# A change to a kernel

A Trainium2 kernel in raw Bass. Each change is traced through the code before it is run; then its result is given, and at the end why.

## The inputs

From the reference program:

~~~python
D_MODEL = 1024
BATCH = 1
SEQ = 256
DEPTH = 2
N_MIXERS = 2
HEAD_DIM = 64
N_HEADS = D_MODEL // HEAD_DIM
N_RWKV = (DEPTH + 1) // 2
N_MOBA = DEPTH // 2
DECAY_LORA = max(32, int(round(1.8 * D_MODEL ** 0.5 / 32)) * 32)
AAA_LORA = max(32, int(round(1.8 * D_MODEL ** 0.5 / 32)) * 32)
GATE_LORA = max(32, int(round(0.6 * D_MODEL ** 0.8 / 32)) * 32)
GN_EPS = HEAD_DIM * 1e-5
MOBA_BLOCK = 256
MOBA_TOPK = 3
Q_CHUNK = 128
ROPE_THETA = 10000.0
D_FF = -(-8 * D_MODEL // (3 * 256)) * 256
ALPHA = (2 * DEPTH) ** 0.25
BETA = (8 * DEPTH) ** -0.25
LN_EPS = 1e-5
DEPTH_2 = 1
N_MEM = 256
D_MIX = D_MODEL
ML_HEADS = 4
ML_DH = D_MIX // 2 // ML_HEADS
ML_W = ML_HEADS * ML_DH
ML_CHUNK = 64
CONV_W = 4
FX_HEADS = 8
FX_DH = (D_MIX - ML_W) // FX_HEADS
FX_W = FX_HEADS * FX_DH
Q_BLOCK = 128
X_HEADS = 4
X_DH = D_MODEL // X_HEADS
D_FF_2 = 4 * D_MODEL
EPS = 1e-6
IN_SIZES = (2 * ML_W, ML_W, ML_W, ML_HEADS, ML_HEADS, FX_W, FX_W, FX_W, FX_HEADS)
def setup_inputs(seed=0):
    out = dict(first_inputs(seed))
    for name, value in second_inputs(seed + 1).items():
        if name != "x":
            out[name + "_2"] = value
    return out
def setup_inputs(seed=0):
    import zlib
    import numpy as np
    out = dict(_drawn_inputs(seed))
    spreads = {}
    factors = {'rwkv_w1': 7.351,
     'rwkv_w2': 7.217,
     'rwkv_a0': 5.047,
     'rwkv_k_k': 7.266,
     'rwkv_k_a': 4.284,
     'rwkv_gn_g': 4.895,
     'rwkv_gn_b': 7.794,
     'ml_conv_b_2': 8.0,
     'ml_b_i_2': 64.0,
     'ml_b_f_2': 31.176,
     'fx_b_f_2': 26.648,
     'ln_x_2': 5.053,
     'ln_mem_2': 3.577}
    for name, (base, spread) in spreads.items():
        noise = np.random.default_rng([zlib.crc32(name.encode()), seed]).standard_normal(out[name].shape)
        drawn = base * np.exp(spread * noise) if base else spread * noise
        out[name] = __import__('jax').numpy.asarray(drawn.astype(out[name].dtype))
    for name, factor in factors.items():
        out[name] = (out[name] * factor).astype(out[name].dtype)
    return out
~~~

## The kernel

This version passes the check below. Parts that the changes do not touch are left out, as marked.

~~~python
from contextlib import ExitStack
import numpy as np
import concourse.bass as bass
from concourse import mybir
F32 = mybir.dt.float32
F32R = mybir.dt.float32r
ALU = mybir.AluOpType
ACT = mybir.ActivationFunctionType
AX_X = mybir.AxisListType.X
P = 128
T = 256
TT = T // P
C = 1024
KT = C // P
HD = 64
# ... lines 16 to 127 left out
def build(nc, d, out, upto=99):
    plan, first = weight_plan()
    n_slabs = len(plan)
    with ExitStack() as ctx:
        def sb(name, shape, dt=F32, where=None):
            return (where or ctx).enter_context(nc.sbuf_tensor(name, shape, dt))
        def sem(name):
            return ctx.enter_context(nc.semaphore(name))
        ps = ctx.enter_context(nc.psum_tensor("ps", [P, 8, 512], F32))
# ... lines 137 to 140 left out
        mix_hi = sb("mix_hi", [P, KT, T], F32R)
# ... lines 142 to 157 left out
        with ExitStack() as a_rw:
# ... lines 159 to 168 left out
            with ExitStack() as a:
                rx_hi = sb("rx_hi", [P, KT, T], F32R, a)
                rx_lo = sb("rx_lo", [P, KT, T], F32R, a)
                xt = sb("xt", [P, KT, T], where=a)
                xx = sb("xx", [P, KT, T], where=a)
                mixed = sb("mixed", [P, 2, KT, T], where=a)
# ... lines 175 to 209 left out
        x_fm = sb("x_fm", [P, KT, T], where=a_m)
# ... lines 211 to 214 left out
        gate_w = sb("gate_w", [P, KT, 16], where=a_m)
# ... lines 216 to 230 left out
        with ExitStack() as a:
# ... lines 232 to 247 left out
            ml_y = x_fm[:, 0:4, :].rearrange("p a (b c) -> p (a b) c", c=P)
            ml_sq = x_fm[:, 4:8, :].rearrange("p a (b c) -> p (a b) c", c=P)
# ... lines 250 to 253 left out
            cr_o = sb("cr_o", [P, 2, T], where=a)
            zero_m = sb("zero_m", [P, T], where=a)
        raw_loaded = [sem(f"raw_loaded{i}") for i in range(RAW)]
        hi_done, lo_dve, lo_pool, slab_done = sem("hi_done"), sem("lo_dve"), sem("lo_pool"), sem("slab_done")
        dve_step, act_step, pool_step = sem("dve_step"), sem("act_step"), sem("pool_step")
        consts_loaded, par_loaded, x_loaded, xt_loaded = (
            sem("consts_loaded"), sem("par_loaded"), sem("x_loaded"), sem("xt_loaded"))
        lora1_loaded, lora2_loaded, lora2_used = sem("lora1_loaded"), sem("lora2_loaded"), sem("lora2_used")
        out_stored = sem("out_stored")
        eps_set = sem("eps_set")
        def lo_engine(i):
            return ("dve", i // 2 + 1) if i % 2 == 0 else ("pool", i // 2 + 1)
        def wait_slab(pe, i):
# ... lines 267 to 271 left out
        pe_step = sem("pe_step")
        HEADS = [0, 2, 1, 3]
        mixed_ready = sem("mixed_ready")
        mix_hi_done, mix_lo_done = sem("mix_hi_done"), sem("mix_lo_done")
        lora1_mm, lora1_out = sem("lora1_mm"), sem("lora1_out")
        proj_taken = sem("proj_taken")
        aux_ready, aux_taken = sem("aux_ready"), sem("aux_taken")
        kk2_ready, rkr_ready, cum_ready, exp_done, prep_ready = (
            sem(n) for n in ("kk2_ready", "rkr_ready", "cum_ready", "exp_done", "prep_ready"))
        inv_ready = [sem(f"inv_ready{t}") for t in range(TT)]
        inv_taken = [sem(f"inv_taken{t}") for t in range(TT)]
        nt_taken = [sem(f"nt_taken{t}") for t in range(TT)]
        yvar_ready, ysd_ready, y_ready, rwkv_lo_done = (
            sem(n) for n in ("yvar_ready", "ysd_ready", "y_ready", "rwkv_lo_done"))
        bonus_ready = sem("bonus_ready")
        gate_lora_loaded, cprev_ready, kmod_ready, kk_ready, a_ready, ymean_ready, ysq_ready, yrs_ready = (
            sem(n) for n in ("gate_lora_loaded", "cprev_ready", "kmod_ready", "kk_ready", "a_ready", "ymean_ready",
# ... lines 289 to 304 left out
        stat_ready, sd_ready, xn_ready, tr_ready, xfm_ready, xhi_ready, xlo_ready, xtm_ready = (
            sem(n) for n in ("stat_ready", "sd_ready", "xn_ready", "tr_ready", "xfm_ready", "xhi_ready",
                             "xlo_ready", "xtm_ready"))
        gain_loaded = sem("gain_loaded")
        ffn_act, ffn_taken, hid_hi_done, hid_ready = (
            sem(n) for n in ("ffn_act", "ffn_taken", "hid_hi_done", "hid_ready"))
        p_taken = sem("p_taken")
        late_loaded = sem("late_loaded")
        rot_ready, rope_done, scores_ready, masked_ready, exp_ready, p_ready, pt_ready, pt_taken = (
            sem(n) for n in ("rot_ready", "rope_done", "scores_ready", "masked_ready", "exp_ready", "p_ready",
                             "pt_ready", "pt_taken"))
        o_ready, o_taken, o_lo_done = sem("o_ready"), sem("o_taken"), sem("o_lo_done")
        conv_ready, silu_ready, gate_mm, gate_abs, gate_ln, gate_rows, gate_tr, gate_cols, em_ready = (
            sem(n) for n in ("conv_ready", "silu_ready", "gate_mm", "gate_abs", "gate_ln", "gate_rows", "gate_tr",
                             "gate_cols", "em_ready"))
        row_ready, row_taken, w_ready, ml_var, ml_sd, ml_ready, ml_tr, ml_fm = (
            sem(n) for n in ("row_ready", "row_taken", "w_ready", "ml_var", "ml_sd", "ml_ready", "ml_tr", "ml_fm"))
        half_done = sem("half_done")
        rstd_ready, xn0_ready, xn_act, xn_dve = sem("rstd_ready"), sem("xn0_ready"), sem("xn_act"), sem("xn_dve")
        mem_loaded, final_ready = sem("mem_loaded"), sem("final_ready")
# ... lines 325 to 337 left out
        P_FIRST = {"qkv": 0, "ml_qk": 12, "ml_v": 16, "ml_o": 18, "fx_qk": 20, "fx_v": 24, "x_k": 26, "x_v": 30, "x_q": 34}
        def memory_slab(n):
            return first["x_k"] + n
# ... lines 341 to 351 left out
            def link(ins):
                count[0] += 1
                ins.then_inc(s, 1)
                eng.wait_ge(s, count[0])
# ... lines 356 to 358 left out
        def _(sp):
            def load_wa(g):
                for dst, src in ((w2, d["w2"]), (a2, d["a2"])):
                    sp.dma_start(dst[:, :], src[:, 256 * g:256 * g + 256]).then_inc(lora2_loaded, 16)
            def load_g(g):
                at = slice(256 * g, 256 * g + 256)
                for dst, src in ((g2, d["g2"][0:P]), (g2b, d["g2"][P:GLORA])):
# ... lines 366 to 373 stand in the diff
                    if i == 17:
                        sp.wait_ge(rwkv_lo_done, 4)
                    sp.wait_ge(lo_dve if who == "dve" else lo_pool, n)
# ... lines 377 to 383 stand in the diff
                    for g in range(1, 4):
                        sp.wait_ge(aux_ready, aux_at(g - 1, A_A) + 1)
                        load_wa(g)
                    for g in range(1, 4):
                        sp.wait_ge(aux_ready, aux_at(g - 1, A_G) + 1)
                        sp.wait_ge(y_ready, g)
                        load_g(g)
                        if g == 3:
                            sp.wait_ge(aux_ready, aux_at(2, A_Y) + 1)
                            sp.dma_start(x_tm[:, :, :], d["x"]).then_inc(x_loaded, 16)
        @block.scalar
        def _(act):
            link = chain(act, act_step)
            def hi(i):
# ... lines 398 to 402 left out
                nc.scalar.copy(w_hi[:, i % WS, :], w_raw[:, i % RAW, :]).then_inc(hi_done, 1)
            def take_proj(i):
                act.wait_ge(slab_done, i + 1)
                n, g = i // 4, i % 4
                if n == 2:
                    nc.scalar.copy(v_tm[:, :, 256 * g:256 * g + 256],
                                   ps[:, v_bank(i), :].rearrange("p (a b) -> p a b", a=2)).then_inc(proj_taken, 1)
                else:
                    dst = (r_fm, k_fm)[n]
# ... lines 412 to 422 stand in the diff
            nc.scalar.dma_start(base_c[:, :], d["const_base"]).then_inc(consts_loaded, 16)
# ... lines 424 to 430 stand in the diff
            nc.scalar.activation(tanh_w[:, :], ps[0:LORA, 4, 0:T], ACT.Tanh).then_inc(lora1_out, 1)
            act.wait_ge(lora1_mm, 2)
# ... lines 433 to 439 stand in the diff
            nc.scalar.activation(sig_g[:, :], ps[:, 6, 0:T], ACT.Sigmoid).then_inc(lora1_out, 1)
            nc.scalar.activation(sig_g2[:, :], ps[0:GLORA - P, 7, 0:T], ACT.Sigmoid).then_inc(lora1_out, 1)
            def aux(g, k):
# ... lines 443 to 445 left out
            def squares(g):
                if g:
# ... lines 448 to 454 stand in the diff
                    ins = nc.scalar.activation(kmod[:, 2 * m:2 * m + 2, :], k2, ACT.Square,
                                               scale=pcol("rwkv_k_k", 2 * g + m))
# ... lines 457 to 464 left out
            def step(g, k):
                z = aux(g, k)
                if k in (A_W, A_A):
                    name, dst = (("rwkv_w0", sw), ("rwkv_a0", av))[k == A_A]
                    for m in range(2):
                        ins = nc.scalar.activation(dst[:, 2 * m:2 * m + 2, :], z[:, T * m:T * m + T].rearrange(
# ... lines 471 to 473 left out
                elif k == A_BON:
                    ins = nc.scalar.copy(bon[:, g, :], z[:, 0:8])
                elif k == A_BK:
                    ins = nc.scalar.copy(bk_tm[:, g % 2, :, :, :].rearrange("p a b c -> p (a b c)"), z)
                elif k == A_G:
                    ins = nc.scalar.copy(g_sb[:, :, :], z.rearrange("p (a b) -> p a b", a=2))
                elif k in (A_U0, A_U1):
                    ins = nc.scalar.copy(u_m[:, :], z[:, 0:256])
                elif k in (A_SA0, A_SA1):
                    ins = nc.scalar.copy(sa_m[:, k == A_SA1, :], z[:, 0:256])
# ... lines 484 to 487 left out
                elif k == A_Y:
                    ins = nc.scalar.copy(y_sb[:, :, :], z.rearrange("p (h c) -> p h c", h=8))
                else:
# ... lines 491 to 493 left out
                    nc.scalar.copy(y_fm[:, :, :], z)
                    ins = nc.scalar.copy(mix_hi[:, 2 * g:2 * g + 2, :], z)
# ... lines 496 to 510 left out
            for g in range(4):
                for t in range(TT):
                    act.wait_ge(inv_ready[t], INVR * g + 2)
                    nc.scalar.copy(nt_m[:, t].rearrange("p a b -> p (a b)"), ps[:, 4 + 3 * t, :]).then_inc(nt_taken[t], 1)
# ... lines 515 to 529 left out
            def after(i):
                hi(i + WS)
# ... lines 532 to 566 left out
            def high_part(q, i):
                if i in (1, 2):
                    act.wait_ge(xfm_ready, 2 * FM_NORMS.index(q) + i)
                nc.scalar.copy(x_hi[:, 2 * i:2 * i + 2, :], x_fm[:, 2 * i:2 * i + 2, :]).then_inc(xhi_ready, 1)
# ... lines 571 to 586 left out
            def ffn(name):
                s0, n, h0 = FFN[name]
                for j in range(n + 1):
# ... lines 590 to 592 left out
                    if j < n:
# ... lines 594 to 603 left out
                        nc.scalar.copy(hid_hi[:, j % 3, :], hid[:, j % 2, :]).then_inc(hid_hi_done, 1)
# ... lines 605 to 618 left out
            def take_pt(u, dst, n):
                act.wait_ge(pt_ready, u + 1)
                nc.scalar.copy(dst[:, u % 4, 0:n], ps[:, 4 + u % 4, 0:n]).then_inc(pt_taken, 1)
            def take_o(o, bank, o_sb, f2, ready=None):
# ... lines 623 to 627 left out
                nc.scalar.copy(mix_hi[:, f2, :], z).then_inc(o_taken, 1)
# ... lines 629 to 632 left out
            nc.scalar.dma_start(rope_c[:, :], d["const_rope"]).then_inc(late_loaded, 16)
            nc.scalar.dma_start(gsel[:, :], d["const_gates"]).then_inc(late_loaded, 16)
            nc.scalar.dma_start(gate_w[:, :, :], d["gate_w"]).then_inc(late_loaded, 16)
            nc.scalar.dma_start(gate_bf[:, :], d["gate_b"][0:12]).then_inc(late_loaded, 16)
            nc.scalar.dma_start(gate_bi[:, :], d["gate_b"][12:16]).then_inc(late_loaded, 16)
# ... lines 638 to 674 left out
            nc.scalar.copy(tc[:, :, :], ps[:, 3, 0:P].rearrange("p (a b) -> p a b", a=2)).then_inc(gate_cols, 1)
# ... lines 676 to 685 left out
            dst = lambda j: fx_v[:, :, 256 * j:256 * j + 256]
# ... lines 687 to 691 left out
            def take_memory(n):
                j = n % 4
                act.wait_ge(slab_done, memory_slab(n) + 1)
                z = ps[:, 2, :].rearrange("p (a b) -> p a b", a=2)
                dst = gain[:, :, 256 * j:256 * j + 256] if n >= 4 else xk_fm[:, 2 * j:2 * j + 2, 0:T]
                nc.scalar.copy(dst, z).then_inc(p_taken, 1)
# ... lines 698 to 718 left out
            for b in range(2):
                act.wait_ge(ml_fm, b + 1)
                nc.scalar.copy(mix_hi[:, 2 * b:2 * b + 2, :], se_o[:, :, :]).then_inc(o_taken, 1)
# ... lines 722 to 751 left out
        def _(pool):
            plink = chain(pool, pool_step)
            def lo(i):
# ... lines 755 to 757 left out
                nc.gpsimd.tensor_tensor(w_lo[:, i % WS, :], w_raw[:, i % RAW, :], w_hi[:, i % WS, :].bitcast(F32),
                                        ALU.subtract).then_inc(lo_pool, 1)
            for i in range(first["rwkv_o"]):
                lo(i)
            def operands(g):
# ... lines 763 to 765 left out
                tt(cprev[:, :, :], cum[:, :, :], sw[:, :, :], ALU.subtract).then_inc(cprev_ready, 1)
# ... lines 767 to 779 left out
            def outputs(g):
                at = slice(256 * g, 256 * g + 256)
                tt = nc.gpsimd.tensor_tensor
                pool.wait_ge(ymean_ready, g + 1)
                plink(tt(y_sb[:, :, :], y_sb[:, :, :], along(ymean[:, :], HD), ALU.subtract))
# ... lines 785 to 823 left out
            for q, last in enumerate((first["rwkv_o"] + 3, first["ffn0"] + 32, first["moba_o"] + 3)):
# ... lines 825 to 834 left out
        def _(dve):
            link = chain(dve, dve_step)
            V = nc.vector
            for n, e in enumerate((LN_EPS, GN_EPS, RMS_EPS)):
                ins = V.memset(eps_c[:, n:n + 1], e)
            link(ins)
            def lo(i):
                if i >= n_slabs or lo_engine(i)[0] != "dve":
                    return
# ... lines 844 to 869 stand in the diff
            mix_low(1, 1, mix_lo, mix_hi)
            mix(2)
            lo(4)
            mix(3)
            lo(6)
            mix(4)
            dve.wait_ge(slab_done, 4)
            mix_low(2, 4, rx_lo, rx_hi)
            mix(5)
            for i in range(8, 12, 2):
                lo(i)
            dve.wait_ge(consts_loaded, 32)
            dve.wait_ge(par_loaded, 16)
# ... lines 883 to 886 left out
            def decays(g):
# ... lines 888 to 892 left out
                link(V.tensor_tensor(sdec[:, g, :], cum[:, :, :].rearrange("p (a t) c -> p a t c", t=TT)[:, :, 0, P - 1],
                                     mid[:, :, 0], ALU.subtract))
                link(V.tensor_tensor(sdec[:, g, :], sdec[:, g, :], mid[:, :, 1], ALU.add))
                V.tensor_tensor(cum[:, :, :], cum[:, :, :], along(smid[:, :], P), ALU.subtract).then_inc(cum_ready, 1)
            def modified_k(g):
                dve.wait_ge(aux_taken, aux_at(g, A_A) + 1)
                dve.wait_ge(aux_ready, aux_at(g, A_KK) + 1)
                for m in range(2):
                    at = slice(2 * m, 2 * m + 2)
                    ins = V.tensor_scalar(kmod[:, at, :], av[:, at, :], 1.0, pcol("rwkv_k_a", 2 * g + m),
                                          ALU.subtract, ALU.mult)
# ... lines 904 to 906 left out
            def normalized_k(g, m):
                at = slice(2 * m, 2 * m + 2)
# ... lines 909 to 928 left out
            def mix_out_low(g):
                dve.wait_ge(aux_taken, aux_at(g, A_YT) + 1)
                V.tensor_tensor(mix_lo[:, 2 * g:2 * g + 2, :], y_fm[:, :, :], mix_hi[:, 2 * g:2 * g + 2, :].bitcast(F32),
                                ALU.subtract).then_inc(rwkv_lo_done, 1)
            def last_outputs():
                y_mean(3)
                dve.wait_ge(ymean_ready, 4)
                link(V.tensor_tensor(y_sb[:, :, :], y_sb[:, :, :], along(ymean[:, :], HD), ALU.subtract))
# ... lines 937 to 1015 left out
            def after(i):
                lo(i + WS)
# ... lines 1018 to 1026 left out
            def norm_tokens(q, src, scale=None, last_slab=None, half=None):
# ... lines 1028 to 1059 left out
                else:
# ... lines 1061 to 1063 left out
                    if q != 8:
                        normalized(0, slice(0, C)).then_inc(xn0_ready, 1)
# ... lines 1066 to 1082 left out
            def low_part(q, i):
                dve.wait_ge(xhi_ready, 4 * FM_NORMS.index(q) + i + 1)
                k = slice(2 * i, 2 * i + 2)
                V.tensor_tensor(x_lo[:, k, :], x_fm[:, k, :], x_hi[:, k, :].bitcast(F32), ALU.subtract)\
                 .then_inc(xlo_ready, 1)
# ... lines 1088 to 1102 left out
            def ffn(name):
                s0, n, h0 = FFN[name]
                for j in range(n + 1):
                    up, down = ffn_slabs(name, j)
                    if j < n:
# ... lines 1108 to 1120 left out
                        V.tensor_tensor(hid_lo[:, j % 3, :], hid[:, j % 2, :], hid_hi[:, j % 3, :].bitcast(F32),
                                        ALU.subtract).then_inc(hid_ready, 1)
# ... lines 1123 to 1141 left out
            def out_low(o, o_sb, f2):
                dve.wait_ge(o_taken, o + 1)
                V.tensor_tensor(mix_lo[:, f2, :], o_sb[:, :, :], mix_hi[:, f2, :].bitcast(F32),
                                ALU.subtract).then_inc(o_lo_done, 1)
# ... lines 1146 to 1148 left out
            dve.wait_ge(x_loaded, 16)
# ... lines 1150 to 1155 left out
            dve.wait_ge(late_loaded, 80)
            cos, sin = rope_c[:, 0:T], rope_c[:, T:2 * T]
            def rope(g, n):
                src, dst, c = ((ma_q, ma_q2, HD ** -0.5), (ma_k, ma_k2, 1.0))[n]
# ... lines 1160 to 1164 left out
                V.tensor_tensor(dst[:, :, :], dst[:, :, :], rt[:, :, :], ALU.add).then_inc(rope_done, 1)
# ... lines 1166 to 1196 left out
            dve.wait_ge(late_loaded, 80)
            dve.wait_ge(gate_mm, 1)
# ... lines 1199 to 1203 left out
            link(V.tensor_tensor(zf[:, :], zf[:, :], za[:, :], ALU.subtract))
            link(V.tensor_tensor_scan(gst[0:12, :], ones_t[:, :], zf[:, :], 0.0, ALU.mult, ALU.add))
            link(V.tensor_tensor(gi[0:4, :], gi[0:4, :], gst[0:4, :], ALU.subtract))
            V.tensor_tensor_scan(gst[32:36, :], ones_t[0:4, :], gi[0:4, :], 0.0, ALU.mult, ALU.max).then_inc(gate_rows, 1)
            for j in range(4):
                after(first["ml_qk"] + j)
            dve.wait_ge(mem_loaded, 16)
            norm_tokens(5, gain)
            dve.wait_ge(p_taken, P_FIRST["ml_qk"] + 4)
# ... lines 1213 to 1233 left out
            def rows(u, n):
                dve.wait_ge(row_ready, n + 1)
                for t, c0, c1 in CAUSAL:
                    z = ps[:, 3, 0:c1 - c0]
                    dst = bias[:, u, c0:c1]
                    if n < 4:
                        ins = V.scalar_tensor_tensor(dst, z, tc[:, t, 32 + n:33 + n], causal[:, c0:c1], ALU.subtract, ALU.add)
                    else:
                        link(V.tensor_scalar(dst, z, -1.0, tc[:, t, n:n + 1], ALU.mult, ALU.add))
                        ins = V.tensor_tensor(dst, dst, causal[:, c0:c1], ALU.add)
                ins.then_inc(row_taken, 1)
            for j in range(2):
                after(first["ml_o"] + j)
            for j in range(4):
                rows(j, j)
# ... lines 1249 to 1260 left out
            def fx_probs(g):
                for u in range(4):
                    probs(U_FX + 4 * g + u, se_s, CAUSAL)
            after(memory_slab(0))
            for u in range(4):
                dve.wait_ge(scores_ready, U_ML + u + 1)
                dve.wait_ge(w_ready, u + 1)
                for t, c0, c1 in CAUSAL:
                    ins = V.tensor_tensor_reduce(out=se_s[:, u, c0:c1], in0=ps[:, 4 + u, c0:c1], in1=bias[:, u, c0:c1],
                                                 scale=1.0, scalar=0.0, op0=ALU.mult, op1=ALU.add,
# ... lines 1271 to 1282 stand in the diff
            link(V.reciprocal(den[:, :], den[:, :]))
            fx_masked(0)
            dve.wait_ge(o_ready, O_ML + 2)
# ... lines 1286 to 1291 left out
            fx_probs(0)
            after(memory_slab(3))
            dve.wait_ge(ml_sd, 1)
            link(V.reciprocal(ml_rs[:, :], ml_rs[:, :]))
            link(V.tensor_tensor(ml_y, ml_y, along(ml_rs[:, :], P), ALU.mult))
# ... lines 1297 to 1306 stand in the diff
                for m in range(2):
                    ins = V.tensor_scalar(se_o[:, m, :], ps[:, b, T * m:T * m + T], pcol("ml_norm_2", 2 * b + m), None, ALU.mult)
                ins.then_inc(ml_fm, 1)
                out_low(O_FX + 1 + b, se_o, slice(2 * b, 2 * b + 2))
            rows(2, 10)
# ... lines 1312 to 1319 stand in the diff
            norm(6, x_tm, 1.0, first["mix_o"] + 3, 5)
            after(first["mix_o"] + 3)
            for j in range(4):
# ... lines 1323 to 1328 left out
            for u in range(4):
                out_low(O_X + u, cr_o, slice(2 * u, 2 * u + 2))
# ... lines 1331 to 1341 left out
        @block.tensor
        def _(pe):
            def three(out, hi_l, lo_l, hi_r, lo_r, start, stop):
# ... lines 1345 to 1358 stand in the diff
            def wide_tm(i, hi_x, lo_x, bank, x_first=None):
                wait_slab(pe, i)
                wh, wl = wview(w_hi, i, "wide"), wview(w_lo, i, "wide")
                for t in range(TT):
                    for k in range(KT):
                        f = slice(P * t, P * t + P)
                        last = three(ps[:, bank, T * t:T * t + T], hi_x[:, k, f], lo_x[:, k, f], wh[:, k, :], wl[:, k, :],
                                     k == 0, k == KT - 1)
                last.then_inc(slab_done, 1)
            def tall_half(i, hi_x, lo_x, start, stop, t, base=0):
# ... lines 1369 to 1371 left out
                for k in range(2):
                    for n in range(2):
                        f, c = slice(P * t, P * t + P), slice(512 * n, 512 * n + 512)
                        last = three(ps[:, base + 2 * t + n, :], hi_x[:, k, f], lo_x[:, k, f], wh[:, k, c], wl[:, k, c],
# ... lines 1376 to 1379 left out
            def tall(i, hi_x, lo_x, start, stop, base=0, signal_half=False):
                for t in range(TT):
                    last = tall_half(i, hi_x, lo_x, start, stop, t, base)
                    if signal_half and t == 0:
                        last.then_inc(half_done, 1)
# ... lines 1385 to 1391 stand in the diff
                    for k in range(KT):
# ... lines 1393 to 1409 stand in the diff
                    pe.wait_ge(aux_taken, n - 1)
                return ps[:, n % 2, :]
            def tok(t):
                return slice(P * t, P * t + P)
            def head(h):
                return slice(HD * (h % 2), HD * (h % 2) + HD), h // 2
            def step(g, k):
# ... lines 1417 to 1420 left out
                if k in (A_W, A_A):
                    pe.wait_ge(lora2_loaded, 32 * (g + 1))
                    w, src = ((w2, tanh_w), (a2, lora_a))[k == A_A]
                    for m in range(2):
                        last = mm(z[:, T * m:T * m + T], w[:, P * m:P * m + P], src[:, :], start=True, stop=True)
                elif k == A_KK:
                    pe.wait_ge(kk2_ready, g + 1)
                    last = mm(z, rc("headones"), kmod[:, :, :].rearrange("p a b -> p (a b)"), start=True, stop=True)
                elif k == A_BON:
                    pe.wait_ge(rkr_ready, g + 1)
                    for t in range(TT):
                        for m in range(2):
                            last = mm(z[:, 4 * t + 2 * m:4 * t + 2 * m + 2], sw[:, 2 * m + t, :], rk_sel[:, 2 * g + m, :],
# ... lines 1434 to 1439 left out
                elif k == A_G:
                    pe.wait_ge(gate_lora_loaded, 64 * (g + 1))
                    for t in range(TT):
                        mm(z[:, T * t:T * t + T], sig_g[:, tok(t)], g2[:, :], start=True, stop=False)
                        last = mm(z[:, T * t:T * t + T], sig_g2[:, tok(t)], g2b[:, :], start=False, stop=True)
                elif k in (A_U0, A_U1):
                    for s, h in enumerate(HEADS):
                        q, m = head(h)
                        o = z[:, HD * h:HD * h + HD]
                        if t:
# ... lines 1450 to 1453 left out
                            mm(o, ar[q, 2 * g + m, t, 0, :], state[q, m, :], start=True, stop=False)
                        last = mm(o, ak_g[:, t, s], v(t, h), start=not t, stop=True)
                elif k in (A_SA0, A_SA1):
                    pe.wait_ge(aux_taken, aux_at(g, A_U1 if t else A_U0) + 1)
                    pe.wait_ge(inv_taken[t], INV * (g + 1))
                    for s, h in enumerate(HEADS):
                        last = mm(z[:, HD * h:HD * h + HD], d_g[:, t, s], u_m[:, HD * h:HD * h + HD], start=True, stop=True)
                elif k == A_ST:
                    pe.wait_ge(aux_taken, aux_at(g, A_SA0) + 1)
                    for h in range(4):
                        q, m = head(h)
                        o = z[q, HD * m:HD * m + HD]
                        mm(o, bk_tm[:, g % 2, 0, m, q], sa_m[:, 0, HD * h:HD * h + HD], start=True, stop=False)
                        last = mm(o, bk_tm[:, g % 2, 1, m, q], v(0, h), start=False, stop=True)
                elif k == A_Y:
                    pe.wait_ge(aux_taken, aux_at(g, A_SA1) + 1)
                    for t in range(TT):
                        for s, h in enumerate(HEADS):
# ... lines 1472 to 1475 left out
                            if t:
                                mm(o, ar[q, 2 * g + m, t, 1, :], state[q, m, :], start=True, stop=False)
                            mm(o, rb_g[:, t, s], sa_m[:, t, HD * h:HD * h + HD], start=not t, stop=False)
                            last = mm(o, rk_g[:, t, s], v(t, h), start=False, stop=True)
# ... lines 1480 to 1486 left out
            for i in range(8, 12):
                pe.wait_ge(proj_taken, i - 1)
                wide_tm(i, rx_hi, rx_lo, v_bank(i))
                if i == 8:
                    pe.wait_ge(proj_taken, 6)
                    pe.wait_ge(lora1_out, 4)
                    pe.wait_ge(consts_loaded, 32)
# ... lines 1494 to 1549 left out
            halves = [(i, t) for i in range(3) for t in range(TT)]
            for n, k in tail_steps:
                step(n, k)
                if n == 3 and k in (A_ST, A_U1, A_SA1, A_Y):
# ... lines 1554 to 1558 left out
                    halves = halves[1:]
# ... lines 1560 to 1576 left out
            def product(section, count):
                pe.wait_ge(o_taken, count)
                for i in range(4):
                    pe.wait_ge(o_lo_done, count - 3 + i if section != "mix_o" else count - (i < 3))
                    tall(first[section] + i, mix_hi[:, 2 * i:2 * i + 2, :], mix_lo[:, 2 * i:2 * i + 2, :], i == 0, i == 3,
                         signal_half=i == 3)
            def ffn(name, q):
                s0, n, h0 = FFN[name]
                first_use = 4 * FM_NORMS.index(q)
                for j in range(n + 1):
                    up, down = ffn_slabs(name, j)
                    if j < n:
                        if h0 + j >= 2:
                            pe.wait_ge(ffn_taken, h0 + j - 1)
                        for m, i in enumerate(up):
                            wide_fm(i, x_hi, x_lo, 4 + 2 * (j % 2) + m, first_use if j == 0 and m == 0 else None)
# ... lines 1593 to 1596 left out
            def project(n, i, wide, x_first=None):
                if n >= 3:
                    pe.wait_ge(p_taken, max(n - 2, P_FIRST["x_q"]) if n >= P_FIRST["x_q"] else n - 2)
                wide(i, x_hi, x_lo, n % 3, x_first)
            def p_transposes(u, s, kind):
                pe.wait_ge(p_ready, u + 1)
                for n, (c0, tq, tk) in enumerate(BLOCKS[kind]):
# ... lines 1604 to 1610 left out
            def rotate(g, n):
                if g == 0 and n == 0:
                    pe.wait_ge(late_loaded, 80)
# ... lines 1614 to 1618 left out
                mm(ps[:, 3, :], rope_c[:, 2 * T:2 * T + P], (ma_q, ma_k)[n][:, :, :].rearrange("p a b -> p (a b)"),
                   start=True, stop=True).then_inc(rot_ready, 1)
            for g in range(-1, 4):
                if g >= 0:
# ... lines 1623 to 1625 left out
                    for s, h in enumerate(HEADS):
                        q, m = head(h)
                        for t, c0, c1 in CAUSAL:
                            last = mm(ps[:, 4 + s, c0:c1], ma_q2[q, m, tok(t)], ma_k2[q, m, 0:c1 - c0], start=True, stop=True)
                        last.then_inc(scores_ready, 1)
                if g < 3:
                    n = 3 * (g + 1)
                    project(n, first["qkv"] + n, wide_fm, 4 if g < 0 else None)
                    project(n + 1, first["qkv"] + n + 1, wide_fm)
# ... lines 1635 to 1637 left out
                if g >= 0:
# ... lines 1639 to 1642 left out
                    for s, h in enumerate(HEADS):
# ... lines 1644 to 1646 left out
                        mm(ps[q, 3, T * m:T * m + T], v(0), ma_p[:, s, 0:T], start=True, stop=False)
                        last = mm(ps[q, 3, T * m + P:T * m + T], v(1), ma_p[:, s, T:T + P], start=False, stop=True)
                    last.then_inc(o_ready, 1)
            product("moba_o", 4)
# ... lines 1651 to 1663 stand in the diff
                    last = nc.tensor.transpose(ps[:, 3, HD * t:HD * t + HD], gst[:, tok(t)], ident[0:HD, 0:HD])
                last.then_inc(gate_tr, 1)
            def memory_product(n):
                pe.wait_ge(p_taken, P_FIRST["x_k"] + n)
                (wide_tm if n >= 4 else wide_fm)(memory_slab(n), x_hi, x_lo, 2)
            def row(n):
# ... lines 1670 to 1673 left out
                r, src = (4, gi) if n < 4 else (12, gst)
                mm(ps[:, 3, 0:T], gsel[0:r, P * n:P * n + P], src[0:r, :], start=True, stop=True).then_inc(row_ready, 1)
            for name, n, kind in (("ml_qk", 4, wide_fm), ("ml_v", 2, wide_tm), ("ml_o", 2, wide_tm),
# ... lines 1677 to 1682 stand in the diff
                    transposes(5)
                    gate_columns()
            def fx_scores(g):
                pe.wait_ge(pt_taken, U_FX + 4 * g)
                for s, h in enumerate(HEADS):
                    q, m = head(h)
                    for t, c0, c1 in CAUSAL:
                        last = mm(ps[:, 4 + s, c0:c1], fx_q[q, 2 * g + m, tok(t)], fx_k[q, 2 * g + m, 0:c1 - c0],
                                  start=True, stop=True)
                    last.then_inc(scores_ready, 1)
            def fx_outputs(g):
# ... lines 1694 to 1696 left out
                for s, h in enumerate(HEADS):
# ... lines 1698 to 1700 left out
                    mm(ps[q, 3, T * m:T * m + T], v(0), se_p[:, s, 0:T], start=True, stop=False)
                    last = mm(ps[q, 3, T * m + P:T * m + T], v(1), se_p[:, s, T:T + P], start=False, stop=True)
# ... lines 1703 to 1712 left out
            for u in range(4):
                for t, c0, c1 in CAUSAL:
                    last = mm(ps[:, 4 + u, c0:c1], conv_out[:, u, tok(t)], conv_out[:, 4 + u, 0:c1 - c0], start=True, stop=True)
                last.then_inc(scores_ready, 1)
            pe.wait_ge(xlo_ready, 20)
# ... lines 1718 to 1725 left out
            for t in range(TT):
                for u in range(4):
# ... lines 1728 to 1730 left out
                    last = mm(o, se_p[:, u, P * t:P * t + P], v(0), start=True, stop=not t)
                    if t:
                        last = mm(o, se_p[:, u, T:T + P], v(1), start=False, stop=True)
# ... lines 1734 to 1806 left out
    for which, names in CONST_SETS.items():
# ... lines 1808 to 1820 left out
~~~

## The check

Each version is built for the chip and then run in the instruction-level simulator with its race detector on. The run must end, and the outputs must be finite and agree with the reference within bounds. A version can fail by a data race, a semaphore race, a deadlock, NaN or inf, wrong values, a read of memory that it has not written, or a refusal by the build. The simulator fills memory that was never written with NaN and refuses most reads of bytes that still belong to an earlier tile.

## Change 1, to the kernel above

~~~diff
--- before.py
+++ after.py
@@ -366,8 +366,9 @@
                     sp.dma_start(dst[:, :], src[:, at]).then_inc(gate_lora_loaded, 16)
                 for dst, src in ((gn_g, d["gn_g"]), (gn_b, d["gn_b"])):
                     sp.dma_start(dst[:, :], src[:, at].partition_broadcast(P)).then_inc(gate_lora_loaded, 16)
-            sp.dma_start(xt[:, :, :], d["xT"]).then_inc(xt_loaded, 16)
             sp.dma_start(par[:, :], d["params"]).then_inc(par_loaded, 16)
+            for k in (slice(0, KT // 2), slice(KT // 2, KT)):
+                sp.dma_start(xt[:, k, :], d["xT"][:, k]).then_inc(xt_loaded, 16)
             for i in range(n_slabs):
                 if i >= RAW:
                     who, n = lo_engine(i - RAW)
@@ -377,7 +378,7 @@
                 sp.dma_start(w_raw[:, i % RAW, :], d["weights"][i]).then_inc(raw_loaded[i % RAW], 16)
                 if i == 11:
                     sp.wait_ge(lora1_mm, 3)
-                    sp.wait_ge(mix_lo_done, 3)
+                    sp.wait_ge(mix_lo_done, 4)
                     load_wa(0)
                     load_g(0)
                 if i == 16:
@@ -412,11 +413,12 @@
                     nc.scalar.copy(dst[:, 4 * g:4 * g + 4, :],
                                    ps[:, i % 4, :].rearrange("p (a b) -> p a b", a=4)).then_inc(proj_taken, 1)
                 hi(i + WS)
-            def mix_high(q, dst, n):
-                act.wait_ge(mixed_ready, q + 1)
-                nc.scalar.copy(dst[:, :, :], mixed[:, q % 2, :, :]).then_inc(mix_hi_done, 1)
+            def mix_high(q, dst, k=slice(0, KT)):
+                act.wait_ge(mixed_ready, q + 1 + (k.stop == KT))
+                nc.scalar.copy(dst[:, k, :], mixed[:, q % 2, k, :]).then_inc(mix_hi_done, 1)
             hi(0)
-            mix_high(0, rx_hi, 0)
+            mix_high(0, rx_hi, slice(0, KT // 2))
+            mix_high(0, rx_hi, slice(KT // 2, KT))
             nc.scalar.dma_start(w1[:, :, :], d["w1"]).then_inc(lora1_loaded, 16)
             nc.scalar.dma_start(a1[:, :, :], d["a1"]).then_inc(lora1_loaded, 16)
             nc.scalar.dma_start(g1[:, :, :], d["g1"]).then_inc(lora1_loaded, 16)
@@ -424,7 +426,7 @@
             nc.scalar.dma_start(rw_c[:, :], d["const_rwkv"]).then_inc(consts_loaded, 16)
             hi(1)
             hi(2)
-            mix_high(1, mix_hi, 1)
+            mix_high(1, mix_hi)
             for i in range(4):
                 take_proj(i)
             act.wait_ge(lora1_mm, 1)
@@ -433,7 +435,7 @@
             nc.scalar.copy(lora_a[:, :], ps[0:LORA, 5, 0:T]).then_inc(lora1_out, 1)
             take_proj(4)
             act.wait_ge(slab_done, 4)
-            mix_high(4, rx_hi, 2)
+            mix_high(4, rx_hi)
             for i in range(5, 8):
                 take_proj(i)
             act.wait_ge(lora1_mm, 3)
@@ -448,7 +450,7 @@
                     act.wait_ge(prep_ready, g)
                     act.wait_ge(a_ready, g)
                 else:
-                    act.wait_ge(mix_lo_done, 3)
+                    act.wait_ge(mix_lo_done, 4)
                 for m in range(2):
                     k2 = k_fm[:, 4 * g + 2 * m:4 * g + 2 * m + 2, :]
                     nc.scalar.activation(kk[:, 2 * m:2 * m + 2, :], k2, ACT.Copy, scale=pcol("rwkv_k_k", 2 * g + m))
@@ -844,26 +846,29 @@
                 dve.wait_ge(hi_done, i + 1)
                 V.tensor_tensor(w_lo[:, i % WS, :], w_raw[:, i % RAW, :], w_hi[:, i % WS, :].bitcast(F32),
                                 ALU.subtract).then_inc(lo_dve, 1)
-            def mix(q):
+            def mix(q, ks=slice(0, KT)):
                 if q in (2, 3):
-                    dve.wait_ge(mix_hi_done, q - 1)
-                    dve.wait_ge(mix_lo_done, q - 1)
+                    dve.wait_ge(mix_hi_done, q)
+                    dve.wait_ge(mix_lo_done, q)
                 elif q in (4, 5):
                     dve.wait_ge(lora1_mm, q - 3)
-                for k in range(KT):
+                for k in range(ks.start, ks.stop):
                     ins = V.scalar_tensor_tensor(mixed[:, q % 2, k, :], xx[:, k, :], pcol("rwkv_mu", KT * MIXES[q][1] + k),
                                                  xt[:, k, :], ALU.mult, ALU.add)
                 ins.then_inc(mixed_ready, 1)
-            def mix_low(n, q, dst, high):
-                dve.wait_ge(mix_hi_done, n + 1)
-                V.tensor_tensor(dst[:, :, :], mixed[:, q % 2, :, :], high[:, :, :].bitcast(F32),
+            def mix_low(n, q, dst, high, k=slice(0, KT)):
+                dve.wait_ge(mix_hi_done, n + 1 + (k.stop == KT))
+                V.tensor_tensor(dst[:, k, :], mixed[:, q % 2, k, :], high[:, k, :].bitcast(F32),
                                 ALU.subtract).then_inc(mix_lo_done, 1)
-            dve.wait_ge(xt_loaded, 16)
             dve.wait_ge(par_loaded, 16)
-            V.tensor_tensor(xx[:, :, 1:T], xt[:, :, 0:T - 1], xt[:, :, 1:T], ALU.subtract)
-            link(V.tensor_scalar(xx[:, :, 0:1], xt[:, :, 0:1], -1.0, None, ALU.mult))
-            mix(0)
-            mix_low(0, 0, rx_lo, rx_hi)
+            halves = (slice(0, KT // 2), slice(KT // 2, KT))
+            for n, k in enumerate(halves):
+                dve.wait_ge(xt_loaded, 16 * (n + 1))
+                V.tensor_tensor(xx[:, k, 1:T], xt[:, k, 0:T - 1], xt[:, k, 1:T], ALU.subtract)
+                link(V.tensor_scalar(xx[:, k, 0:1], xt[:, k, 0:1], -1.0, None, ALU.mult))
+                mix(0, k)
+            for k in halves:
+                mix_low(0, 0, rx_lo, rx_hi, k)
             lo(0)
             mix(1)
             lo(2)
@@ -1271,12 +1276,12 @@
                                                  accum_out=den[:, 4 * t + u:4 * t + u + 1])
                 ins.then_inc(p_ready, 1)
             dve.wait_ge(p_ready, U_ML + 4)
+            rows(0, 4)
             after(memory_slab(1))
-            rows(0, 4)
             rows(1, 5)
-            after(memory_slab(2))
             rows(2, 6)
             rows(3, 7)
+            after(memory_slab(2))
             dve.wait_ge(em_ready, 2)
             link(V.scalar_tensor_tensor(den[:, :], den[:, :], -1.0, den[:, :], ALU.mult, ALU.max))
             link(V.tensor_tensor(den[:, :], den[:, :], em[:, :], ALU.max))
@@ -1297,10 +1302,10 @@
             V.tensor_tensor(ml_y, ml_y, ml_o[:, :, :].rearrange("p t (h c) -> p (t h) c", c=P),
                             ALU.mult).then_inc(ml_ready, 1)
             out_low(O_FX, se_o, slice(4, 6))
+            rows(0, 8)
             after(memory_slab(4))
-            rows(0, 8)
+            rows(1, 9)
             after(memory_slab(5))
-            rows(1, 9)
             for b in range(2):
                 dve.wait_ge(ml_tr, b + 1)
                 dve.wait_ge(o_lo_done, O_FX + 1 + b)
@@ -1312,8 +1317,8 @@
             after(memory_slab(6))
             rows(3, 11)
             fx_masked(1)
+            fx_probs(1)
             after(memory_slab(7))
-            fx_probs(1)
             out_low(O_FX + 3, se_o, slice(6, 8))
             for i in range(3):
                 after(first["mix_o"] + i)
@@ -1345,14 +1350,14 @@
                 nc.tensor.matmul(out, hi_l, hi_r, start=start, stop=False)
                 nc.tensor.matmul(out, hi_l, lo_r, start=False, stop=False)
                 return nc.tensor.matmul(out, lo_l, hi_r, start=False, stop=stop)
-            def wide_fm(i, hi_x, lo_x, bank, x_first=None):
+            def wide_fm(i, hi_x, lo_x, bank, x_first=None, x_ready=xlo_ready, part=2):
                 wait_slab(pe, i)
                 wh, wl = wview(w_hi, i, "wide"), wview(w_lo, i, "wide")
                 for m in range(2):
                     for k in range(KT):
                         f = slice(P * m, P * m + P)
-                        if x_first is not None and m == 0 and k % 2 == 0:
-                            pe.wait_ge(xlo_ready, x_first + k // 2 + 1)
+                        if x_first is not None and m == 0 and k % part == 0:
+                            pe.wait_ge(x_ready, x_first + k // part + 1)
                         last = three(ps[:, bank, T * m:T * m + T], wh[:, k, f], wl[:, k, f], hi_x[:, k, :], lo_x[:, k, :],
                                      k == 0, k == KT - 1)
                 last.then_inc(slab_done, 1)
@@ -1385,7 +1390,7 @@
             mm = nc.tensor.matmul
             fence = chain(pe, pe_step)
             def lora1(w, n, parts, q):
-                pe.wait_ge(mixed_ready, q + 1)
+                pe.wait_ge(mixed_ready, q + 2)
                 if n == 0:
                     pe.wait_ge(lora1_loaded, 48)
                 for bank, lo_c, hi_c in parts:
@@ -1393,17 +1398,16 @@
                         last = mm(ps[0:hi_c - lo_c, bank, 0:T], w[:, k, lo_c:hi_c], mixed[:, q % 2, k, :],
                                   start=k == 0, stop=k == KT - 1)
                 last.then_inc(lora1_mm, 1)
-            pe.wait_ge(mix_lo_done, 1)
             for i in range(4):
-                wide_fm(i, rx_hi, rx_lo, i % 4)
+                wide_fm(i, rx_hi, rx_lo, i % 4, None if i else 0, mix_lo_done, KT // 2)
             lora1(w1, 0, [(4, 0, LORA)], 2)
             lora1(a1, 1, [(5, 0, LORA)], 3)
-            pe.wait_ge(mix_lo_done, 2)
+            pe.wait_ge(mix_lo_done, 3)
             for i in range(4, 8):
                 pe.wait_ge(proj_taken, i - 3)
                 wide_fm(i, mix_hi, mix_lo, i % 4)
             lora1(g1, 2, [(6, 0, P), (7, P, GLORA)], 5)
-            pe.wait_ge(mix_lo_done, 3)
+            pe.wait_ge(mix_lo_done, 4)
             def aux_bank(g, k):
                 n = aux_at(g, k)
                 if n >= 2:
@@ -1651,13 +1655,14 @@
             transposes(2)
             ffn("ffn1", 2)
             transposes(4)
-            pe.wait_ge(xhi_ready, 16)
-            pe.wait_ge(late_loaded, 80)
-            for k in range(KT):
-                mm(ps[0:12, 3, 0:T], gate_w[:, k, 0:12], x_fm[:, k, :], start=k == 0, stop=k == KT - 1)
-            for k in range(KT):
-                last = mm(ps[0:4, 3, T:2 * T], gate_w[:, k, 12:16], x_fm[:, k, :], start=k == 0, stop=k == KT - 1)
-            last.then_inc(gate_mm, 1)
+            def gates():
+                pe.wait_ge(xhi_ready, 16)
+                pe.wait_ge(late_loaded, 80)
+                for k in range(KT):
+                    mm(ps[0:12, 3, 0:T], gate_w[:, k, 0:12], x_fm[:, k, :], start=k == 0, stop=k == KT - 1)
+                for k in range(KT):
+                    last = mm(ps[0:4, 3, T:2 * T], gate_w[:, k, 12:16], x_fm[:, k, :], start=k == 0, stop=k == KT - 1)
+                last.then_inc(gate_mm, 1)
             def gate_columns():
                 pe.wait_ge(gate_rows, 1)
                 for t in range(TT):
@@ -1677,6 +1682,8 @@
                                   ("fx_qk", 4, wide_fm), ("fx_v", 2, wide_tm)):
                 for j in range(n):
                     project(P_FIRST[name] + j, first[name] + j, kind, 12 if name == "ml_qk" and j == 0 else None)
+                    if name == "ml_qk" and j == 0:
+                        gates()
                     if name == "fx_qk":
                         row(j)
                 if name == "ml_v":
~~~

### Trace

1. The hunks in order.
 - SP start: the `xt` load is split into two DMAs, k 0:4 and 4:8. Both increment `xt_loaded` by 16, and `par` now goes first.
 - SP at i == 11: the `mix_lo_done` threshold goes from 3 to 4.
 - ACT `mix_high`: gains a slice `k`, new `mixed_ready` thresholds, and two half calls for q=0 into `rx_hi`.
 - ACT calls for q=1 and q=4: the third argument is dropped.
 - ACT `squares(0)`: `mix_lo_done` 3 to 4.
 - DVE: `mix`, `mix_low` and the opening sequence over `xx`, `xt`, `mixed`, `rx_lo` are halved, with new counts.
 - DVE late: `rows(0, 4)`, `after(memory_slab(2))`, `rows(0, 8)`, `rows(1, 9)` and `fx_probs(1)` change places with `after` calls.
 - PE `wide_fm`: parameters `x_ready` and `part`.
 - PE `lora1`: waits `q + 2`; the opening `mix_lo_done` waits change.
 - PE: the gate product becomes `gates()`, called after the first ml_qk product, in bank 3.

2. Split load. The writers are `sp.dma_start(xt[:, k, :], d["xT"][:, k]).then_inc(xt_loaded, 16)` for k = 0:4 and then 4:8. Nothing stands between the two issues, so both are in flight together. Each destination is [128, 4, 256] fp32, 4 KiB per partition, and the source slice has the same form. Together they cover all eight k, so every byte of `xt` has a writer.

3. Readers of `xt`. DVE runs `dve.wait_ge(xt_loaded, 16 * (n + 1))`: n=0 waits for 16, n=1 for 32. After the first wait it reads `xt[:, 0:4, ...]`. Question: does 16 mean that the first DMA has landed? The counter receives up to 16 unit increments from each of two DMAs. The Trainium skill's DMA page says the participating engines finish independently, and that completion is not FIFO per issuing engine. It also says that when two in-flight DMAs share a semaphore, a wait for the first multiple can be filled by early engine completions of the second. For example, 15 increments of the first half plus 1 of the second give 16 while one engine's partitions of the first half have not landed.

4. Does something else order the halves? The DVE wait before the loop is `par_loaded` 16. `par` is issued before both, by a separate DMA on its own semaphore, so its completion says nothing about either half. SP does not wait between the halves. The wait for 16 on `xt_loaded` therefore can be met by increments of different DMAs, and the reads of `xt[:, 0:4]` hang on it. The suspicion does not close. The wait for 32 at n=1 is a full total and is sound.

5. Contrast with other shared DMA semaphores. `consts_loaded` has two DMAs and is waited at 32. `lora1_loaded` has three and is waited at 48. `late_loaded` has five and is waited at 80. For `lora2_loaded` at 32 * (g + 1), `load_wa(g)` is issued only after `aux_ready` of g-1, and PE reached that after its own wait for the previous total. `raw_loaded` is one semaphore per slot. These are total waits or separated rounds; the new 16 is a partial wait with two loads in flight.

6. `mixed_ready` counts. The increments are mix(0) halves 1 and 2, mix(1) 3, mix(2) 4, mix(3) 5, mix(4) 6, mix(5) 7. ACT waits `q + 1 + (k.stop == KT)`: q=0 first half 1, second half 2; q=1 gives 3; q=4 gives 6. PE `lora1` waits q + 2: 4, 5 and 7 for q = 2, 3, 5. All match.

7. `mix_hi_done` and `mix_lo_done`. ACT increments high to 1, 2 (halves), 3 (q=1), 4 (q=4). `mix_low` waits `n + 1 + (k.stop == KT)`: 1, 2, 3, 4. Low increments run the same way to 4. `mix(2)` overwrites `mixed[:, 0]` after both reach 2, and `mix(3)` overwrites `mixed[:, 1]` after both reach 3. `mix(4)` and `mix(5)` wait for `lora1_mm` 1 and 2, the readers of those slots. SP and `squares(0)` now wait for 4, the last increment. These close.

8. DVE opening order. `link` waits for the `xx` column before `mix(0, k)` reads `xx`. The wider subtract precedes the small column op on DVE's strict FIFO, so `link`'s wait for that op's increment covers the subtract too. Both `mix` halves are issued before any `mix_low` waits on ACT, so no cycle arises. `mix_low` reads `mixed` after ACT's copy, which waited for the mix increment.

9. PE `wide_fm(0, ..., 0, mix_lo_done, 4)`. For m=0, k=0 waits 0 + 0 + 1 = 1, and k=4 waits 0 + 1 + 1 = 2. For m=1 both halves are present. i = 1..3 follow in PE order and pass None. Slabs 4..7 wait for 3 (`mix_lo` full), and later V slabs for 4. With the default `part=2`, the old k // 2 behaviour is unchanged. `mix_high(4, rx_hi)` still follows `slab_done` 4, and so does its low part.

10. Moved `rows` and `after`. `rows(0, 4)` waits `row_ready` 5 and writes `bias[:, 0]` after `p_ready` reached U_ML + 4, so the previous readers on DVE are past. An `after(i)` on DVE makes at most the low part of slab i + WS, so delaying it past a row holds PE only if PE needs that later slab before that row. The PE order of rows 4 to 11 among memory products is in lines left out; no printed line shows a cycle.

11. `fx_probs(1)` before `after(memory_slab(7))`. The lo there serves slab memory_slab(7) + WS. The PE lines between are left out, so nothing printed contradicts the move.

12. `gates()`. It now follows `project(12, ...)`, which uses bank 12 % 3 = 0, while gates write bank 3. Its waits, `xhi_ready` 16 and `late_loaded` 80, move with it. The product itself waits on `xlo_ready` up to 16, so `x_fm` is complete. DVE's `gate_mm` 1 wait precedes `after(first["ml_qk"] + j)`, whose lo serves a slab WS ahead, so PE's first product does not depend on it. `gate_columns` comes later, after ml_v. This closes as far as printed.

13. Weighing. The counts of the mixing pipeline agree, and the late moves show no fault in printed lines. The one open fault is at the very start: `xt_loaded` >= 16 with two unordered DMAs adding to it, a wait that different increments can meet. It is met before anything else, and it is present in the program on every schedule even where the loads happen to land in order. The associated early read of `xt` is its consequence. The forecast is that the race detector rejects the wait as a semaphore race. The remaining chance of passing is that the detector treats two loads of one queue as completing in order.

Verdict before the run: it fails with a semaphore race (chance of passing: 17 in 100).

### Result

The version failed with a semaphore race.

~~~text
SemaphoreRace: DVE (I-2178) waits for semaphore $113 xt_loaded >= 16, which can be met by SP (I-53) (incremented it to 16) and also by SP (I-54) (incremented it to 32): on hardware the wait may pass after either.
~~~

## Trying a fix

Steps 3 and 4 of the trace found this fault. The message has DVE (I-2178) waiting for `xt_loaded` >= 16 while SP (I-53) and SP (I-54), the two half loads in flight together, both feed that semaphore. Each half needs its own semaphore; step 5 finds no second printed case.

~~~diff
--- before.py
+++ after.py
@@ -258,5 +258,5 @@
         dve_step, act_step, pool_step = sem("dve_step"), sem("act_step"), sem("pool_step")
         consts_loaded, par_loaded, x_loaded, xt_loaded = (
-            sem("consts_loaded"), sem("par_loaded"), sem("x_loaded"), sem("xt_loaded"))
+            sem("consts_loaded"), sem("par_loaded"), sem("x_loaded"), [sem(f"xt_loaded{i}") for i in range(2)])
         lora1_loaded, lora2_loaded, lora2_used = sem("lora1_loaded"), sem("lora2_loaded"), sem("lora2_used")
         out_stored = sem("out_stored")
@@ -368,6 +368,6 @@
                     sp.dma_start(dst[:, :], src[:, at].partition_broadcast(P)).then_inc(gate_lora_loaded, 16)
             sp.dma_start(par[:, :], d["params"]).then_inc(par_loaded, 16)
-            for k in (slice(0, KT // 2), slice(KT // 2, KT)):
-                sp.dma_start(xt[:, k, :], d["xT"][:, k]).then_inc(xt_loaded, 16)
+            for n, k in enumerate((slice(0, KT // 2), slice(KT // 2, KT))):
+                sp.dma_start(xt[:, k, :], d["xT"][:, k]).then_inc(xt_loaded[n], 16)
             for i in range(n_slabs):
                 if i >= RAW:
@@ -864,5 +864,5 @@
             halves = (slice(0, KT // 2), slice(KT // 2, KT))
             for n, k in enumerate(halves):
-                dve.wait_ge(xt_loaded, 16 * (n + 1))
+                dve.wait_ge(xt_loaded[n], 16)
                 V.tensor_tensor(xx[:, k, 1:T], xt[:, k, 0:T - 1], xt[:, k, 1:T], ALU.subtract)
                 link(V.tensor_scalar(xx[:, k, 0:1], xt[:, k, 0:1], -1.0, None, ALU.mult))
~~~

Each wait for 16 is now the full total of one load, so no increment of the other half can meet it, and the reads of `xt[:, k, ...]` follow their own half. One more semaphore is allocated, likely within the 256 on the core, of which some are reserved. A left-out use of `xt_loaded` would break the build, though none is likely. The larger risk is a deadlock or race that the first message hid, in the moved `rows`, `fx_probs(1)` or `gates()`, whose PE and ACT order is partly left out. Chance of passing: 82 in 100.

The patched version passed the check.

The run bears out the cause: with one semaphore per half, both waits are met in full by one load each, and no hidden fault shows in the check; the patched version was not run on a chip. The patch cures the fault, adds no order between the two loads and gives up none of the change, at the price of one more semaphore. No other printed place needs mending. The moved `rows`, `fx_probs(1)` and `gates()` were checked only together, and part of the PE and ACT order around them is left out above.

## Why change 1 failed

The deciding rule is in the Trainium skill's DMA page: SDMA engines finish independently, so a threshold below the total of the DMAs in flight on one semaphore can be filled with part of each. Before the change, one DMA loaded all of `xt`, so the threshold was the full total. A chip could read stale `xt` into `xx` and `mixed`: the page reports stale partitions in such a case on trn2. For this kernel that is not run.

The trace in hindsight. The forecast of the trace was right. Steps 3 and 4 decided it, and they hold; step 5 correctly set the partial wait against the full-total waits. The counts of steps 6 and 7 hold when recounted. Steps 10 and 11 rested partly on left-out PE lines; the patched version keeps those moves and `gates()` unchanged and passes, so their doubts are settled for the check. Step 13's doubt, that the detector might order two loads of one queue, is settled by the message.

To carry over. When one DMA is split so that its consumer can start on the first part, check whether any wait is below the total of increments in flight on that semaphore; each part waited for separately needs its own semaphore, or the later part must be issued only after that wait or after the earlier part has completed.
